# A change to a kernel

A Trainium2 kernel in raw Bass. Each change is traced through the code before it is run; then its result is given, and at the end why.

## The inputs

From the reference program:

~~~python
D_MODEL = 1024
BATCH = 1
SEQ = 2048
DEPTH = 1
HEAD_DIM = 64
DIFF_HEADS = 4
DIFF_V_DIM = 2 * HEAD_DIM
SWA_Q_HEADS = 8
SWA_KV_HEADS = 2
SWA_GROUP = SWA_Q_HEADS // SWA_KV_HEADS
WINDOW = 128
Q_BLOCK = 128
ROPE_THETA = 10000.0
N_GROUPS = 4
EXPERTS_PER_GROUP = 8
N_EXPERTS = N_GROUPS * EXPERTS_PER_GROUP
TOP_K_IN_GROUP = 2
EXPERT_FF = 512
EXPERT_BLOCK = 256
EPS = 1e-6
NEG = -1e30
DIFF_QK_COLS = DIFF_HEADS * 2 * HEAD_DIM
DIFF_V_COLS = DIFF_HEADS * DIFF_V_DIM
SWA_Q_COLS = SWA_Q_HEADS * HEAD_DIM
SWA_KV_COLS = SWA_KV_HEADS * HEAD_DIM
IN_COLS = 2 * DIFF_QK_COLS + DIFF_V_COLS + SWA_Q_COLS + 2 * SWA_KV_COLS
MIX_WIDTH = DIFF_V_COLS + SWA_Q_COLS
SPLITS = [DIFF_QK_COLS, 2 * DIFF_QK_COLS, 2 * DIFF_QK_COLS + DIFF_V_COLS,
          2 * DIFF_QK_COLS + DIFF_V_COLS + SWA_Q_COLS,
          2 * DIFF_QK_COLS + DIFF_V_COLS + SWA_Q_COLS + SWA_KV_COLS]
kernel_name = "hymba_diffattn_swasink_hiermoe"
_drawn_inputs = setup_inputs
def setup_inputs(seed: int = 0) -> dict:
    key = jax.random.key(seed)
    ks = jax.random.split(key, 20)
    f32 = jnp.float32
    L, D = DEPTH, D_MODEL
    nrm = lambda k, shape, s: jax.random.normal(k, shape, f32) * s
    return {
        "x": nrm(ks[0], (BATCH, SEQ, D), 1.0),
        "norm1_g": 1.0 + nrm(ks[1], (L, D), 0.05),
        "w_in": nrm(ks[2], (L, D, IN_COLS), D ** -0.5),
        "lambda_q1": nrm(ks[3], (L, HEAD_DIM), 0.1),
        "lambda_k1": nrm(ks[4], (L, HEAD_DIM), 0.1),
        "lambda_q2": nrm(ks[5], (L, HEAD_DIM), 0.1),
        "lambda_k2": nrm(ks[6], (L, HEAD_DIM), 0.1),
        "subln_g": 1.0 + nrm(ks[7], (L, DIFF_V_DIM), 0.05),
        "sinks": nrm(ks[8], (L, SWA_Q_HEADS), 0.5),
        "w_out": nrm(ks[9], (L, MIX_WIDTH, D), MIX_WIDTH ** -0.5),
        "norm2_g": 1.0 + nrm(ks[10], (L, D), 0.05),
        "w_router_group": nrm(ks[11], (L, D, N_GROUPS), D ** -0.5),
        "b_router_group": nrm(ks[12], (L, N_GROUPS), 0.01),
        "w_router_expert": nrm(ks[13], (L, D, N_EXPERTS), D ** -0.5),
        "b_router_expert": nrm(ks[14], (L, N_EXPERTS), 0.01),
        "w_gate": nrm(ks[15], (L, N_EXPERTS, D, EXPERT_FF), D ** -0.5),
        "w_up": nrm(ks[16], (L, N_EXPERTS, D, EXPERT_FF), D ** -0.5),
        "w_down": nrm(ks[17], (L, N_EXPERTS, EXPERT_FF, D), EXPERT_FF ** -0.5),
        "final_g": 1.0 + nrm(ks[18], (D,), 0.05),
    }
def setup_inputs(seed=0):
    import zlib
    import numpy as np
    out = dict(_drawn_inputs(seed))
    spreads = {}
    factors = {'lambda_q2': 200.0,
     'sinks': 25.583,
     'b_router_group': 3.837,
     'b_router_expert': 3.902,
     'lambda_q1': 2.896}
    for name, (base, spread) in spreads.items():
        noise = np.random.default_rng([zlib.crc32(name.encode()), seed]).standard_normal(out[name].shape)
        drawn = base * np.exp(spread * noise) if base else spread * noise
        out[name] = __import__('jax').numpy.asarray(drawn.astype(out[name].dtype))
    for name, factor in factors.items():
        out[name] = (out[name] * factor).astype(out[name].dtype)
    return out
~~~

## The kernel

This version passes the check below. Parts that the changes do not touch are left out, as marked.

~~~python
import math
from contextlib import ExitStack
import numpy as np
import concourse.bass as bass
from concourse import mybir
F32 = mybir.dt.float32
F32R = mybir.dt.float32r
BF16 = mybir.dt.bfloat16
I32 = mybir.dt.int32
ALU = mybir.AluOpType
ACT = mybir.ActivationFunctionType
AX = mybir.AxisListType
# ... lines 13 to 16 left out
TILES = SEQ // P
HD = 64
DIFF_HEADS = 4
# ... lines 20 to 46 left out
def projection(nc, sem, x, norm1_g, w_in, rope, ident_d, ident, power, passed, qk_d, v_d):
    with ExitStack() as ctx:
# ... lines 49 to 107 left out
        with nc.Block() as block:
# ... lines 109 to 291 left out
            def _(pe):
# ... lines 293 to 297 left out
                def group(t, s, g):
# ... lines 299 to 301 left out
                    if not (static(t) and t == 0):
                        if g == 0:
                            pe.wait_ge(rope_read, t * 4 - 3)
                        elif g == 1:
# ... lines 306 to 340 left out
def attention(nc, sem, qk_d, v_d, lambdas, sinks, ident, passed, masks_d, o_d, mix_d, acc_d, n2_d, slots_d, empty_d,
# ... lines 342 to 361 left out
    STEPS = []
# ... lines 363 to 370 left out
    N = len(STEPS)
    ROWS = len(ORDER)
# ... lines 373 to 376 left out
    LAST = {m: max(n for n in range(N) if STEPS[n][5] == m) for m in range(ROWS)}
    ENDS = {n: m for m, n in LAST.items()}
    STATS = [7 if ORDER[m][0] == "window" else 6 if LAST[m] > FIRST[m] else 1 for m in range(ROWS)]
    STAT_END = [sum(STATS[:m + 1]) for m in range(ROWS)]
    LONG = [m for m in range(ROWS) if LAST[m] > FIRST[m]]
    PLACE = [sum(ORDER[k][0] == ORDER[m][0] for k in range(m)) for m in range(ROWS)]
# ... lines 383 to 389 left out
    with ExitStack() as ctx:
# ... lines 391 to 460 left out
        with nc.Block() as block:
            @block.sync
            def _(sp):
# ... lines 464 to 497 left out
                for m, (kind, h, i) in enumerate(ORDER):
# ... lines 499 to 507 left out
                    sp.dma_start(o_d[i * P:(i + 1) * P, h * DV:(h + 1) * DV], o[:, PLACE[m] % KEEP, :])\
                        .then_inc(stored[PLACE[m] % KEEP], 16)
# ... lines 510 to 523 left out
            def _(act):
# ... lines 525 to 535 left out
                for n in range(SLOTS):
                    if ENDS.get(n - 1) in LONG:
                        m = ENDS[n - 1]
                        a, b = FIRST[m], LAST[m] + 1
# ... lines 540 to 559 left out
                    if n - LAG - 1 in ENDS:
                        m = ENDS[n - LAG - 1]
                        act.wait_ge(pv_done, LAST[m] + 3)
# ... lines 563 to 567 left out
                        else:
                            if PLACE[m] >= KEEP:
                                act.wait_ge(stored[PLACE[m] % KEEP], 16 * (PLACE[m] // KEEP))
                            act.copy(o[:, PLACE[m] % KEEP, :], o_ps[:, 0:DV]).then_inc(o_ready, 1)
# ... lines 572 to 602 left out
            def _(dve):
# ... lines 604 to 622 left out
                def row_maximum(m):
                    a, b, end = FIRST[m], LAST[m] + 1, STAT_END[m]
# ... lines 625 to 637 left out
                def row_scale(m):
                    a, b, end = FIRST[m], LAST[m] + 1, STAT_END[m]
# ... lines 640 to 684 left out
            def _(pe):
# ... lines 686 to 726 left out
                def times_v(u):
# ... lines 728 to 739 left out
                    else:
                        for b in range(w // P):
                            mm = pe.matmul(o_ps[:, 0:DV], aT[:, u % 2, b * P:(b + 1) * P], v[:, h % 2, j // P + b, :],
                                           start=(u == FIRST[m] and b == 0), stop=(u == LAST[m] and b == w // P - 1))
# ... lines 744 to 759 left out
def output_projection(nc, sem, x, o_d, mix_d, wo_hi, wo_lo, wo_raw, wo_split, subln_g, norm2_g, w_rg, b_rg, w_re, b_re,
# ... lines 761 to 764 left out
    DK = DIFF_HEADS
# ... lines 766 to 769 left out
    LAST = TILES - 1
    with ExitStack() as ctx:
# ... lines 772 to 780 left out
        o_raw = sb("o_raw", [P, 2, DK, DV])
        osq = sb("osq", [P, DK, DV], BF16)
        oss = sb("oss", [P, 2, DK])
        ovar = sb("ovar", [P, 2, DK])
        orstd = sb("orstd", [P, 2, DK])
        onorm = sb("onorm", [P, 2, DK, DV])
        swaT = sb("swaT", [P, 2, KD - DK, P])
# ... lines 788 to 812 left out
        both = sb("both5", [P, 2, E], BF16)
        before = sb("before5", [P, 2, E], BF16)
# ... lines 815 to 833 left out
        small_ps = ps("small_ps", [P, 512])
        oT_ps = ps("oT_ps", [P, DK, P])
        lg_ps = [small_ps[:, 0:LOGITS]] * LAST + [proj[:, 0, 0, 0:LOGITS]]
        rank_ps = [small_ps[:, 64:64 + E]] * LAST + [proj[:, 1, 0, 0:E]]
# ... lines 838 to 862 left out
        n2T_ready = sem("p4_n2T_ready")
        lg_ready = sem("p4_lg_ready")
        lg_taken = sem("p4_lg_taken")
# ... lines 866 to 872 left out
        place_step = sem("p5_place_step")
# ... lines 874 to 877 left out
        PLACE = 12
        PLACED = TILES * PLACE
        with nc.Block() as block:
            @block.vector
            def _(dve):
# ... lines 883 to 894 left out
                def sub_norm(t, s):
# ... lines 896 to 898 left out
                    for hd in range(DK):
# ... lines 900 to 903 left out
                def low_swa(t, s):
                    dve.wait_ge(swa_high, t + 1)
                    dve.tensor_tensor(mixT_lo[:, s, DK:, :], swaT[:, s, :, :], mixT_hi[:, s, DK:, :], ALU.subtract)\
                        .then_inc(swa_split, 1)
                def low_o(t, s):
                    dve.wait_ge(o_high, t + 1)
                    dve.tensor_tensor(mixT_lo[:, s, 0:DK, :], oT_ps[:, :, :], mixT_hi[:, s, 0:DK, :], ALU.subtract)\
# ... lines 911 to 916 left out
                def choose(t, s):
# ... lines 918 to 923 left out
                    dve.tensor_tensor(lg[:, s, PAD:], lg_ps[t][:, G:], br_sb[:, G:], ALU.add).then_inc(lg_taken, 1)
# ... lines 925 to 936 left out
                    dve.wait_ge(lg_taken, t + 1)
# ... lines 938 to 952 left out
                def place(t, s):
                    base = t * PLACE
                    dve.wait_ge(counted, t + 1)
                    if t < LAST:
                        dve.tensor_tensor(before[:, 1 - s, :], before[:, s, :], both[:, s, :], ALU.add)
                    dve.tensor_tensor(prod[:, :, :], hot[:, s, :, :],
                                      rank_ps[t].unsqueeze(1).to_broadcast([P, TOPK, E]), ALU.mult)\
                        .then_inc(place_step, 1)
                    dve.tensor_scalar(home[:, :], eidx_f[:, s, :], float(SLOT_BLOCKS), None, ALU.mult)\
                        .then_inc(place_step, 1)
                    for k, op in ((0, ALU.is_lt), (1, ALU.is_gt)):
                        dve.tensor_tensor(later[:, k:k + 1], eidx_f[:, s, 0:1], eidx_f[:, s, 1:2], op)\
                            .then_inc(place_step, 1)
                    dve.wait_ge(place_step, base + 4)
                    with nc.allow_low_precision(reason="ranks are integers below SEQ"):
                        dve.tensor_reduce(rank[:, :], prod[:, :, :], AX.X, ALU.add).then_inc(place_step, 1)
                    dve.wait_ge(place_step, base + 5)
                    dve.tensor_scalar(rank_block[:, :], rank[:, :], 7, None, ALU.arith_shift_right).then_inc(place_step, 1)
                    dve.scalar_tensor_tensor(out=place_to[:, :], in0=rank[:, :], scalar=float(LISTED), in1=home[:, :],
                                             op0=ALU.mult, op1=ALU.add).then_inc(place_step, 1)
                    dve.scalar_tensor_tensor(out=pair[:, t, :, 2].bitcast(I32), in0=later[:, :], scalar=float(SEQ),
                                             in1=consts[:, 2, t:t + 1].to_broadcast([P, TOPK]),
                                             op0=ALU.mult, op1=ALU.add).then_inc(place_step, 1)
                    dve.wait_ge(place_step, base + 8)
                    dve.scalar_tensor_tensor(out=dest[:, t, :], in0=rank_block[:, :], scalar=1.0 - P * LISTED,
                                             in1=place_to[:, :], op0=ALU.mult, op1=ALU.add).then_inc(place_step, 1)
                    dve.wait_ge(gate_exp, 2 * t + 2)
                    dve.scalar_tensor_tensor(out=den[:, :], in0=vexp[:, s:s + 1], scalar=1.0, in1=gsum[:, s:s + 1],
                                             op0=ALU.add, op1=ALU.mult).then_inc(place_step, 1)
                    dve.wait_ge(place_step, base + 10)
                    dve.reciprocal(pair[:, t, 0, 1:2], den[:, :]).then_inc(place_step, 1)
                    dve.wait_ge(place_step, base + 11)
                    dve.tensor_tensor(pair[:, t, 1, 1:2], pair[:, t, 0, 1:2], vexp[:, s:s + 1], ALU.mult)\
                        .then_inc(place_step, 1)
                def block_table():
                    dve.wait_ge(counted, TILES + 1)
                    dve.tensor_scalar(count_i[0:E, :], count_ps, float(P - 1), None, ALU.add).then_inc(place_step, 1)
                    dve.wait_ge(place_step, PLACED + 1)
                    dve.tensor_scalar(nb_i[0:E, :], count_i[0:E, :], 7, None, ALU.arith_shift_right)\
                        .then_inc(place_step, 1)
                    dve.wait_ge(place_step, PLACED + 2)
                    dve.tensor_scalar(nb[0:E, :], nb_i[0:E, :], 1.0, None, ALU.max).then_inc(place_step, 1)
                    dve.wait_ge(counted, TILES + 2)
                    dve.tensor_copy(start_row[:, :], start_ps).then_inc(place_step, 1)
                    dve.wait_ge(place_step, PLACED + 4)
                    dve.tensor_copy(starts[0:1, :], start_row[:, :]).then_inc(place_step, 1)
                    dve.tensor_scalar(end_row[:, :], start_row[:, 1:], -1.0, None, ALU.add).then_inc(place_step, 1)
                    dve.wait_ge(place_step, PLACED + 6)
# ... lines 1001 to 1009 left out
                for t in range(TILES):
                    s = t % 2
                    residual(t, s)
                    if t < LAST:
# ... lines 1014 to 1034 left out
                place(LAST - 1, 1 - LAST % 2)
                choose(LAST, LAST % 2)
                place(LAST, LAST % 2)
                block_table()
            @block.scalar
            def _(act):
                def square_o(t, s):
                    act.wait_ge(tile_in[s], 32 * (t // 2 + 1))
                    if t >= 1:
                        act.wait_ge(oss_ready, DK * t)
                    if t >= 2:
                        act.wait_ge(onorm_ready, t - 1)
                    for hd in range(DK):
                        act.activation(osq[:, hd, :], o_raw[:, s, hd, :], ACT.Square, scale=1.0 / math.sqrt(DV),
                                       accum_out=oss[:, s, hd:hd + 1]).then_inc(oss_ready, 1)
                def high_swa(t, s):
# ... lines 1051 to 1054 left out
                    act.copy(mixT_hi[:, s, DK:, :], swaT[:, s, :, :]).then_inc(swa_high, 1)
                def high_o(t, s):
                    act.wait_ge(o_turned, t + 1)
                    act.copy(mixT_hi[:, s, 0:DK, :], oT_ps[:, :, :]).then_inc(o_high, 1)
# ... lines 1059 to 1061 left out
                    act.copy(piece((wg[0], wu[0]), k), raw).then_inc(hi_ready, 1)
                def turned_n2(t, s):
                    act.wait_ge(n2_turned, t + 1)
                    act.copy(n2T[:, s, :, :], n2t_ps[:, :, :]).then_inc(n2T_ready, 1)
                def gate_exps(t, s):
                    act.wait_ge(choose_step, t * CHOOSE + 8)
                    if t >= 2:
                        act.wait_ge(place_step, (t - 1) * PLACE)
                    if t >= 1:
                        act.wait_ge(gate_exp, 2 * t)
                    act.activation(gexp[:, :], lg[:, s, 0:G], ACT.Exp, bias=ngmax[:, s:s + 1],
                                   accum_out=gsum[:, s:s + 1]).then_inc(gate_exp, 1)
                    act.activation(vexp[:, s:s + 1], top[:, s, 0:1], ACT.Exp, bias=top[:, s, 1:2], scale=-1.0)\
                        .then_inc(gate_exp, 1)
                high_swa(0, 0)
                square_o(0, 0)
                square_o(1, 1)
                high_swa(1, 1)
                high_o(0, 0)
                for t in range(TILES):
                    s = t % 2
                    if t >= 1:
                        turned_n2(t - 1, 1 - s)
                    if t < LAST:
                        high_o(t + 1, 1 - s)
                    act.wait_ge(h_ready, t + 1)
                    if t >= 2:
                        act.wait_ge(n2_ready, t - 1)
                    if t >= 1:
                        act.wait_ge(ss_ready, t)
                    act.activation(sq[:, :], h[:, s, :], ACT.Square, scale=1.0 / math.sqrt(D),
                                   accum_out=ss[:, s:s + 1]).then_inc(ss_ready, 1)
                    if t + 2 < TILES:
                        square_o(t + 2, s)
                        high_swa(t + 2, s)
                    if t < EARLY:
                        high_w(t)
                    if t >= 2:
                        gate_exps(t - 2, s)
                turned_n2(LAST, LAST % 2)
                gate_exps(LAST - 1, 1 - LAST % 2)
                gate_exps(LAST, LAST % 2)
            @block.gpsimd
            def _(pool):
                def sub_root(t, s):
                    pool.wait_ge(oss_ready, t * DK + DK)
                    pool.tensor_tensor(ovar[:, s, :], oss[:, s, :], power[:, 1:2].to_broadcast([P, DK]), ALU.add)\
                        .then_inc(ovar_ready, 1)
                    pool.wait_ge(ovar_ready, t + 1)
                    pool.tensor_tensor(orstd[:, s, :], ovar[:, s, :], power[:, 0:1].to_broadcast([P, DK]), ALU.pow)\
                        .then_inc(orstd_ready, 1)
                def scatter(t):
                    pool.wait_ge(place_step, (t + 1) * PLACE)
                    pool.wait_ge(placed, 1)
                    for k in range(TOPK):
                        pool.indirect_dma_start(slots_d, bass.IndirectOffsetOnAxis(ap=dest[:, t, k:k + 1], axis=0),
                                                pair[:, t, k, :], None).then_inc(scattered, 16)
                sub_root(0, 0)
                sub_root(1, 1)
                pool.wait_ge(tables_ready, 1)
                for k in range(TOPK):
                    ins = pool.tensor_copy(pair[:, :, k, 0].bitcast(I32), tok_i[:, :])
                ins.then_inc(placed, 1)
                for t in range(TILES):
                    s = t % 2
                    pool.wait_ge(ss_ready, t + 1)
                    pool.tensor_tensor(var[:, s:s + 1], ss[:, s:s + 1], power[:, 1:2], ALU.add).then_inc(var_ready, 1)
                    pool.wait_ge(var_ready, t + 1)
                    pool.tensor_tensor(rstd[:, s:s + 1], var[:, s:s + 1], power[:, 0:1], ALU.pow)\
                        .then_inc(rstd_ready, 1)
                    if t + 2 < TILES:
                        sub_root(t + 2, s)
                    if t >= 3:
                        scatter(t - 3)
                for t in range(LAST - 2, TILES):
                    scatter(t)
                pool.wait_ge(scattered, 16 * TOPK * TILES)
                pool.sem_inc(placed, 1)
            @block.tensor
            def _(pe):
# ... lines 1142 to 1148 stand in the diff
                        if t >= 2:
                            pe.wait_ge(h_ready, t - 1)
                    for k in ks:
                        for half in range(2):
# ... lines 1153 to 1159 stand in the diff
                    if t >= 1:
                        pe.wait_ge(o_split, t)
                    for hd in range(DK):
                        mm = pe.transpose(oT_ps[:, hd, :], onorm[:, s, hd, :], ident[:, :])
                    mm.then_inc(o_turned, 1)
                def turn(t, s):
                    pe.wait_ge(n2_ready, t + 1)
                    if t >= 1:
                        pe.wait_ge(n2T_ready, t)
                    for k in range(KD):
                        mm = pe.transpose(n2t_ps[:, k, :], n2[:, s, k * P:(k + 1) * P], ident[:, :])
# ... lines 1171 to 1181 stand in the diff
                    pe.matmul(rank_ps[t], ones[:, :], before[:, s, :], start=False, stop=True).then_inc(counted, 1)
                spin(pe, oT_ps[:, 0, :], ident[:, :], 20)
                for t in range(TILES):
                    s = t % 2
                    project(t, s, range(DK, KD))
                    if t == 0:
                        turn_o(0, 0)
                    if t == 1:
                        pe.wait_ge(const_in, CONSTS)
                    if t == 2:
# ... lines 1192 to 1201 stand in the diff
                spin(pe, spare, ident[:, :], 20)
                turn(LAST, LAST % 2)
                spin(pe, spare, ident[:, :], 8)
                count(LAST - 1, 1 - LAST % 2)
                route(LAST, LAST % 2)
                count(LAST, LAST % 2)
                for last, a in ((False, before), (True, both)):
                    mm = pe.matmul(count_ps, a[:, LAST % 2, :], ones[:, 0:1], start=not last, stop=last)
                mm.then_inc(counted, 1)
                pe.wait_ge(place_step, PLACED + 3)
                pe.matmul(start_ps, nb[0:E, :], tri[0:E, 0:E + 1], start=True, stop=True).then_inc(counted, 1)
            raw = next_raw()
            @block.sync
            def _(sp):
                def load(t, s):
                    sp.dma_start(swaT[:, s, :, :], mix_d[:, :, t * P:(t + 1) * P].rearrange("b p t -> p b t"))\
                        .then_inc(tile_in[s], 16)
                    sp.dma_start(o_raw[:, s, :, :].rearrange("p h d -> p (h d)"), o_d[t * P:(t + 1) * P, :])\
                        .then_inc(tile_in[s], 16)
                def load_x(t, s):
                    sp.dma_start(h[:, s, :], x[t * P:(t + 1) * P, :]).then_inc(x_in[s], 16)
                sp.dma_start(go_bc[:, :], row_broadcast(subln_g, DV)).then_inc(early_in, 16)
                load(0, 0)
                load_x(0, 0)
                load(1, 1)
                load_x(1, 1)
                sp.dma_start(g_bc[:, :], row_broadcast(norm2_g, D)).then_inc(const_in, 16)
                sp.dma_start(wr_sb[:, :, 0:N_GROUPS], w_rg.rearrange("(k p) n -> p k n", p=P)).then_inc(const_in, 16)
                sp.dma_start(wr_sb[:, :, N_GROUPS:], w_re.rearrange("(k p) n -> p k n", p=P)).then_inc(const_in, 16)
                sp.dma_start(br_sb[:, 0:N_GROUPS], row_broadcast(b_rg, N_GROUPS)).then_inc(const_in, 16)
                sp.dma_start(br_sb[:, N_GROUPS:], row_broadcast(b_re, N_EXPERTS)).then_inc(const_in, 16)
                sp.dma_start(tri_f[:, :], tables_d[0, :, :]).then_inc(table_in, 16)
                sp.dma_start(consts[:, :, :], tables_d[1, :, 0:3 * E].rearrange("p (a e) -> p a e", a=3))\
                    .then_inc(table_in, 16)
                def load_w(k):
                    if k >= 2:
                        sp.wait_ge(lo_ready, k - 1)
                    else:
                        sp.wait_ge(wo_split, WO_SPLITS)
                    sp.dma_start(wo_raw[:, k % 2, :].rearrange("p (a b) -> p a b", a=(2, 4, 1)[k // 4]),
                                 source_piece(w_d, 0, k)).then_inc(early_raw[k % 2], 16)
                for t in range(TILES):
                    s = t % 2
                    if t == LAST:
                        sp.wait_ge(proj_ready, TILES)
                        for e, j in FIRST_LOADS:
                            load_pair(sp, w_d, raw, raw_in, e, j)
                    sp.wait_ge(h_ready, t + 1)
                    sp.dma_start(acc_d[t * P:(t + 1) * P, :], h[:, s, :]).then_inc(h_stored[s], 16)
                    if t + 2 < TILES:
                        load(t + 2, s)
                    if t < EARLY:
                        load_w(t)
                    sp.wait_ge(n2_ready, t + 1)
                    sp.dma_start(n2_d[t * P:(t + 1) * P, :], n2[:, s, :]).then_inc(stored[s], 16)
                    if t + 2 < TILES:
                        sp.wait_ge(h_stored[s], 16 * (t // 2 + 1))
                        load_x(t + 2, s)
                for s in range(2):
                    sp.wait_ge(stored[s], 8 * TILES)
                    sp.wait_ge(h_stored[s], 8 * TILES)
MAX_TOK = 1e30
BLOCKS = 64
FF = 512
KF = FF // P
PIECES = 12
PW = 1024
PAIRS = PIECES // 2
EARLY_PIECES = 8
HALF = FF // 2
def piece(w, k):
    if k < 4:
        return w[0][:, 2 * k:2 * k + 2, :]
    if k < 8:
        half, rows = (k - 4) // 2, (k - 4) % 2
        return w[1][:, 4 * rows:4 * rows + 4, half * HALF:(half + 1) * HALF]
    return w[2][:, k - 8:k - 7, :]
def source_piece(w_d, e, k):
    return piece([w[bass.ds(e, 1), :, :].rearrange("o (k p) n -> p (o k) n", p=P) for w in w_d], k)
def source_pair(w_d, e, j):
# ... lines 1282 to 1293 left out
def experts(nc, sem, n2_d, acc_d, slots_d, empty_d, final_g, power, out, w_gate, w_up, w_down, ident, passed, wg, wu, starts, ends, hi_ready,
# ... lines 1295 to 1297 left out
    with ExitStack() as ctx:
# ... lines 1299 to 1369 left out
        def wait_used(eng, b, e, k):
            if k in SIGNALLED:
                eng.wait_ge(piece_used, e * len(SIGNALLED) + (SIGNALLED.index(k) + 1))
            elif k == 3:
                eng.wait_ge(g_done, b + 1)
            elif k == PIECES - 1:
# ... lines 1376 to 1380 left out
        with nc.Block() as block:
# ... lines 1382 to 1480 left out
            def _(act):
# ... lines 1482 to 1494 left out
                def one_block(b, e, replaced, here, after):
                    def highs(*ks):
                        if replaced:
                            for k in ks:
# ... lines 1499 to 1529 left out
            def _(dve):
# ... lines 1531 to 1554 left out
                def one_block(b, e, replaced, here, after):
                    def lows(*ks):
                        if replaced:
                            for k in ks:
# ... lines 1559 to 1726 left out
~~~

## The check

Each version is built for the chip and then run in the instruction-level simulator with its race detector on. The run must end, and the outputs must be finite and agree with the reference within bounds. A version can fail by a data race, a semaphore race, a deadlock, NaN or inf, wrong values, a read of memory that it has not written, or a refusal by the build. The simulator fills memory that was never written with NaN and refuses most reads of bytes that still belong to an earlier tile.

## Change 1, to the kernel above

~~~diff
--- before.py
+++ after.py
@@ -1142,7 +1142,7 @@
                 def project(t, s, ks):
                     if ks[0] == 0:
                         pe.wait_ge(o_split, t + 1)
-                    else:
+                    elif ks[0] == DK:
                         pe.wait_ge(swa_split, t + 1)
                         if t == 0:
                             pe.wait_ge(wo_split, WO_SPLITS)
@@ -1153,7 +1153,7 @@
                             cols = slice(half * 512, (half + 1) * 512)
                             mm = split_product(pe, proj[:, s, half, :], mixT_hi[:, s, k, :], mixT_lo[:, s, k, :],
                                                wo_hi[:, k, cols], wo_lo[:, k, cols], k == DK, k == DK - 1)
-                    if ks[0] == 0:
+                    if ks[-1] == DK - 1:
                         mm.then_inc(proj_ready, 1)
                 def turn_o(t, s):
                     pe.wait_ge(onorm_ready, t + 1)
@@ -1171,11 +1171,17 @@
                     mm.then_inc(n2_turned, 1)
                 def route(t, s):
                     pe.wait_ge(n2T_ready, t + 1)
+                    if 1 <= t < LAST:
+                        pe.wait_ge(lg_taken, t)
+                    if 2 <= t < LAST:
+                        pe.wait_ge(place_step, (t - 2) * PLACE + 1)
                     for k in range(KD):
                         mm = pe.matmul(lg_ps[t], n2T[:, s, k, :], wr_sb[:, k, :], start=(k == 0), stop=(k == KD - 1))
                     mm.then_inc(lg_ready, 1)
                 def count(t, s):
                     pe.wait_ge(choose_step, (t + 1) * CHOOSE)
+                    if t < LAST - 2:
+                        pe.wait_ge(lg_taken, t + 2)
                     if t >= 1:
                         pe.wait_ge(place_step, (t - 1) * PLACE + 1)
                     pe.matmul(rank_ps[t], tri[:, :], both[:, s, :], start=True, stop=False)
@@ -1192,10 +1198,13 @@
                         pe.wait_ge(tables_ready, 1)
                     if t >= 1:
                         turn(t - 1, 1 - s)
-                    project(t, s, range(DK))
+                    project(t, s, range(DK // 2))
+                    if t >= 3:
+                        count(t - 3, 1 - s)
+                    project(t, s, range(DK // 2, DK))
                     if t < LAST:
                         turn_o(t + 1, 1 - s)
-                    if t >= 2:
+                    if t == LAST:
                         count(t - 2, s)
                     if t >= 1:
                         route(t - 1, 1 - s)
~~~

### Trace

1. The diff, hunk by hunk.
- `project`: the `else` becomes `elif ks[0] == DK`; `proj_ready` now fires on `ks[-1] == DK - 1`. Touches the waits on o_split, swa_split, wo_split and h_ready, and the `proj` banks.
- `route`: gains waits on lg_taken >= t and place_step >= (t-2)*PLACE+1. Touches `small_ps`, columns 0 onward.
- `count`: gains a wait on lg_taken >= t+2 for t < LAST-2. Touches `small_ps` columns 64 onward, and `both` and `before`.
- Main loop: project 0..DK is cut into two halves; count(t-3) goes between them; count(t-2) remains only at t == LAST.

2. `project` with DK = 4. Three calls are made per trip: k in 4..KD, k in 0..1, k in 2..3. The first takes the swa_split wait and, nested in it, wo_split at t = 0 and h_ready >= t-1 for t >= 2. The second waits o_split >= t+1. The third waits for nothing, but it follows the second on the same queue and reads mixT slices 2 and 3, which `low_o` splits in one instruction over `0:DK`. The o_split wait already covers them. `ks[-1]` is 3 only in the third call, so proj_ready still rises once per tile, on the matmul with `k == DK - 1`, which carries stop. No premature signal exists.

3. Does count in the middle of the open projection group damage its accumulation? start is set at `k == DK` in `proj[:, s, half]`; count(t-3) for t <= 15 addresses tiles 0..12, and `rank_ps` below LAST is `small_ps`. The Trainium skill's PSUM page says a first matmul clears bits over its own bank and written quadrants only. `small_ps` is [P, 512] fp32, a full 2 KiB bank, separate from `proj`. Of `rank_ps` and `lg_ps`, only rank_ps[15] and lg_ps[15] alias `proj`, and these are issued after the loop. The partial sums stay.

4. Slot arguments. count(t-3, 1-s): (t-3) has the opposite parity of t, so 1-s is right. At t = LAST, count(13, s = 1) is right. Sequence of counts: tile 0 at t = 3, tile 1 at t = 4, ..., 12 at t = 15, then 13 at t = 15, then 14 and 15 after the loop. Sixteen counts in order, so `counted >= t + 1` in `place` keeps its meaning, and TILES+1 and TILES+2 still mark count_ps and start_ps.

5. Bank conflicts in `small_ps`, middle trip t = 8. PE issues count(5), then route(7). Before count(5) the last write was route(6) in trip 7.
- Could VectorE be reading lg of tile 6 while count(5) writes? count(5) waits lg_taken >= 7, which is choose(6)'s last logits read (`dve.wait_ge(lg_taken, t + 1)` shows one increment per tile). Ordered.
- Could it be reading rank of tile 4? place_step >= 4*12+1 = 49 is the `prod` multiply of place(4), the sole reader. Ordered.
- route(7) waits lg_taken >= 7, and place_step >= 5*12+1 = 61, the rank read of place(5), which count(5) just fed. Ordered.

6. First trips. route(0) at t = 1: nothing earlier is in the bank. route(1) at t = 2: lg_taken >= 1. route(2) at t = 3 follows count(0): lg_taken >= 2 and place_step >= 1. count(0) itself waits lg_taken >= 2, the logits of tile 1 written at t = 2. All these sources are issued earlier on PE.

7. Last trip, t = 15. count(12): 12 < 13, so lg_taken >= 14, met by choose(13), whose route ran at t = 14. count(13): no lg_taken wait, but choose_step >= 14*CHOOSE covers choose(13), and route(13) is the newest logits write. It also waits place_step >= 145, place(12)'s rank read, which needs count(12), already issued. route(14) waits lg_taken >= 14 and place_step >= 145, but not place(13). Can place(13) read rank while route(14) writes? This was the old pairing for every trip: count(t-2), then route(t-1) with no wait between them. That unguarded pair is conflict-free only if VectorE takes choose(t-1), which needs the logits of route(t-1), ahead of place(t-2). The VectorE loop body is left out; the passing version's PE order implies choose first. After the loop, count(14) waits place_step >= 157, the rank read of place(13); route(15) and count(15) use `proj`.

8. Reuse of `both` and `before`. choose(t-1) writes `both[:, (t-1)%2]`, the slot count(t-3) reads. count(t-3) now sits in trip t ahead of route(t-1), and the logits choose(t-1) consumes come from that route. The Trainium skill's TensorE page says matmuls start and complete in program order, so the read of `both` is over. place(t-2) writes `before[:, (t-1)%2]`, also read by count(t-3); its `counted >= t-1` includes that count. In the other direction count(t-3) reads `before` written by place(t-4), behind place_step >= (t-4)*12+1. No overwrite is left open.

9. Deadlock. count(t-2) moves to trip t+1. After the loop VectorE starts with place(LAST-1), so place up to LAST-2 lies in hidden lines, seemingly place(t-2) in trip t after choose(t-1). It then needs PE to pass the first half of project(t+1): swa_split and o_split >= t+2, h_ready >= t, and n2_ready >= t+1 for turn(t). Each must be raised by VectorE before place(t-2). residual(t+1) needs proj_ready >= t+2, so the splits are due before that trip starts, but their order against place inside the hidden trip cannot be seen. If place closes the trip, as the code after the loop suggests, all four are met. No printed line makes a cycle.

10. The remaining engines. count(t-3) waits for choose(t-2)'s logits, produced by route(t-2) in the previous PE trip; choose stands before place(t-3) per step 7, so that wait does not wait on itself. ScalarE's gate_exps(t-2) needs choose(t-2) and place_step >= (t-3)*12, i.e. place(t-4), whose count is in PE trip t-1. GpSimd's scatter(t-3) comes after rstd of tile t and needs place(t-3), whose count needs n2 of tile t-1 only. Neither closes a loop. The tail needs place(14), choose(15), place(15) in printed order, matched by count(14), route(15), count(15).

11. Weighing. The riskiest access is count(t-3) writing the bank from which choose(t-2) reads logits; `pe.wait_ge(lg_taken, t + 2)` closes it, and the place_step wait in `route` closes the converse. The residual risk is a deadlock through VectorE's unseen loop order, possible but shown by no printed line. The forecast is that the version passes.

Verdict before the run: it passes the check (chance of passing: 76 in 100).

### Result

The version passed the check. It also gave the right result on a Trainium2 chip.

## Why change 1 passed

A near version failed with a data race:

~~~text
PsumBankConflict: PSUM bank conflict (core 0): PE WRITE(small_ps) and the earlier DVE READ(small_ps) both use PSUM bank 6, partitions 0-31, and nothing orders them: the earlier instruction is DVE instruction #1232 and engine PE is only synchronized with DVE instructions through #1228.
Prior Instruction I-11612 : DVE TensorTensor out=[dt.float32@lg5_set+8:[[80, 128], [1, 32]]] in=[dt.float32@small_ps_set+4:[[512, 128], [1, 32]], dt.float32@b_router_sb_set+4:[[36, 128], [1, 32]]] op=AluOpType.add  update:S[p4_lg_taken]++1
[cut]
~~~

From that version to this one:

~~~diff
--- before.py
+++ after.py
@@ -1172,4 +1172,6 @@
                 def route(t, s):
                     pe.wait_ge(n2T_ready, t + 1)
+                    if 1 <= t < LAST:
+                        pe.wait_ge(lg_taken, t)
                     if 2 <= t < LAST:
                         pe.wait_ge(place_step, (t - 2) * PLACE + 1)
~~~

The easiest place to break is `route(1)` in trip 2. It rewrites `small_ps` while `choose(0)` may still be reading tile 0's logits there. Before the change, `count(t - 2, s)` stood ahead of route, so count(0)'s `choose_step` wait for CHOOSE covered that read. The change moves count(0) to trip 3, and trip 2 has no count. `pe.wait_ge(lg_taken, t)` at t = 1 restores the order.

The near version lacks only that wait and its guard. Its message names a PE write of `small_ps` against a DVE add that updates `p4_lg_taken`. That add is choose's `lg_ps[t][:, G:]` read. Its output starts at `lg5_set+8`, which fits slot s = 0, so the likely pair is choose(0) and route(1).

From trip 3 on, count(t-3) already waits `lg_taken` >= t-1, the same value that route(t-1) needs, so route's wait adds nothing there. The rank reads are closed by the `place_step` waits, except place(13)'s against route(14), where `place_step` >= 145 reaches only place(12) and the order rests on VectorE taking choose(14) ahead of place(13), in lines left out.

The rule comes from the message and the Trainium skill's PSUM page: two engines on one bank and 32-partition quadrant must be ordered, even at disjoint columns.

The trace in hindsight. The forecast was right. Step 6 holds the deciding wait, "route(1) at t = 2: lg_taken >= 1", but does not say that count(0)'s departure made it necessary; step 11 picks count(t-3) as riskiest instead.

Step 7 is false in "route(t-1) with no wait between them": `pe.wait_ge(n2T_ready, t + 1)` stood there, though it does not order the rank read. Step 10 is false in "whose count needs n2 of tile t-1 only": count(t-3) also stands behind `o_split` >= t+1 and waits `lg_taken` >= t-1; no cycle follows.

Steps 7, 9 and 10 rest on VectorE's left-out loop order. The pass settles step 9's deadlock doubt and step 7's route(14) doubt for this checker; the chip gave the right result.

To carry over. When an instruction block moves later on a queue, list which of its waits also protected the instructions behind it, and check the first trips, where the moved block does not yet run, for a PSUM bank shared with another engine's read.
